# A change to a kernel

A Trainium2 kernel in Tile. Each change is traced through the code before it is run; then its result is given, and at the end why.

## The inputs

From the reference program:

~~~python
D_MODEL = 1024
BATCH = 1
SEQ = 256
DEPTH = 2
GRID_W = 64
CTX_LEN = 256
HEAD_DIM = 64
AXIS_DIM = HEAD_DIM // 2
ROPE_THETA = 10000.0
A_HEADS = 6
A_KV = 2
A_GROUP = A_HEADS // A_KV
C_HEADS = 6
C_KV = 2
C_GROUP = C_HEADS // C_KV
POOL_GROUPS = 4
POOL_CH = 64
POOL_WIDTH = POOL_GROUPS * POOL_CH
POOL_WINDOWS = (2, 4, 8, 16)
WINDOW = 128
Q_BLOCK = 128
BAND = Q_BLOCK + 2 * WINDOW
D_FF = 4 * D_MODEL
N_BRANCH = 3
A_QW = A_HEADS * HEAD_DIM
A_KVW = A_KV * HEAD_DIM
C_QW = C_HEADS * HEAD_DIM
C_KVW = C_KV * HEAD_DIM
IN_SPLITS = (A_QW, A_KVW, A_KVW, C_QW, C_KVW, C_KVW, POOL_WIDTH, D_MODEL, D_MODEL, D_MODEL)
IN_WIDTH = A_QW + 2 * A_KVW + C_QW + 2 * C_KVW + POOL_WIDTH + N_BRANCH * D_MODEL
EPS = 1e-6
NEG = -1e30
kernel_name = "hybrid_prefix_gqa_pool_window_block"
_drawn_inputs = setup_inputs
def setup_inputs(seed: int = 0) -> dict:
    key = jax.random.key(seed)
    ks = jax.random.split(key, 24)
    f32 = jnp.float32
    nrm = lambda k, shp, s: jax.random.normal(k, shp, f32) * s
    return {
        "x": nrm(ks[0], (BATCH, SEQ, D_MODEL), 1.0),
        "c": nrm(ks[1], (BATCH, D_MODEL), 1.0),
        "ctx": nrm(ks[2], (BATCH, CTX_LEN, D_MODEL), 1.0),
        "c_ctx": nrm(ks[3], (D_MODEL,), 1.0),
        "w_ada": nrm(ks[4], (DEPTH, D_MODEL, 6 * D_MODEL), 0.5 * D_MODEL ** -0.5),
        "b_ada": nrm(ks[5], (DEPTH, 6 * D_MODEL), 0.02),
        "norm1": 1.0 + nrm(ks[6], (DEPTH, D_MODEL), 0.1),
        "norm2": 1.0 + nrm(ks[7], (DEPTH, D_MODEL), 0.1),
        "w_in": nrm(ks[8], (DEPTH, D_MODEL, IN_WIDTH), D_MODEL ** -0.5),
        "q_norm_a": 1.0 + nrm(ks[9], (DEPTH, HEAD_DIM), 0.1),
        "k_norm_a": 1.0 + nrm(ks[10], (DEPTH, HEAD_DIM), 0.1),
        "q_norm_c": 1.0 + nrm(ks[11], (DEPTH, HEAD_DIM), 0.1),
        "k_norm_c": 1.0 + nrm(ks[12], (DEPTH, HEAD_DIM), 0.1),
        "sink_c": nrm(ks[13], (DEPTH, C_HEADS), 0.5),
        "w_pool": nrm(ks[14], (DEPTH, POOL_GROUPS, POOL_CH, POOL_CH), POOL_CH ** -0.5),
        "pool_scale": 1.0 + nrm(ks[15], (DEPTH, POOL_WIDTH), 0.1),
        "w_br_a": nrm(ks[16], (DEPTH, A_QW, D_MODEL), A_QW ** -0.5),
        "w_br_b": nrm(ks[17], (DEPTH, POOL_WIDTH, D_MODEL), POOL_WIDTH ** -0.5),
        "w_br_c": nrm(ks[18], (DEPTH, C_QW, D_MODEL), C_QW ** -0.5),
        "w_out": nrm(ks[19], (DEPTH, D_MODEL, D_MODEL), D_MODEL ** -0.5),
        "w_mlp1": nrm(ks[20], (DEPTH, D_MODEL, D_FF), D_MODEL ** -0.5),
        "w_mlp2": nrm(ks[21], (DEPTH, D_FF, D_MODEL), D_FF ** -0.5),
    }
def setup_inputs(seed=0):
    import zlib
    import numpy as np
    out = dict(_drawn_inputs(seed))
    spreads = {}
    factors = {'ctx': 3.212,
     'q_norm_a': 8.0,
     'k_norm_a': 8.0,
     'q_norm_c': 8.0,
     'k_norm_c': 8.0,
     'sink_c': 8.0,
     'pool_scale': 2.729}
    for name, (base, spread) in spreads.items():
        noise = np.random.default_rng([zlib.crc32(name.encode()), seed]).standard_normal(out[name].shape)
        drawn = base * np.exp(spread * noise) if base else spread * noise
        out[name] = __import__('jax').numpy.asarray(drawn.astype(out[name].dtype))
    for name, factor in factors.items():
        out[name] = (out[name] * factor).astype(out[name].dtype)
    return out
~~~

## The kernel

This version passes the check below. Parts that the changes do not touch are left out, as marked.

~~~python
from contextlib import ExitStack
import concourse.bass as bass
import concourse.tile as tile
from concourse import mybir
from concourse.masks import make_identity
from concourse._compat import with_exitstack
F32 = mybir.dt.float32
F32R = mybir.dt.float32r
AF = mybir.ActivationFunctionType
ALU = mybir.AluOpType
AX = mybir.AxisListType
PSUM = bass.MemoryType.PSUM
P = 128
D = 1024
KD = D // P
DEPTH = 2
NLAT, NCTX = 256, 256
HD = 64
NH, NKV, NG = 6, 2, 3
DFF = 4096
EPS = 1e-6
SCALE = HD ** -0.5
NEG = -1e30
POOL_WINDOWS = (2, 4, 8, 16)
W_STAGE_BUFS = 3
W_HL_BUFS = 4
B_BUFS = 70
ATT_LANES = 3
ADA_PAUSE = 0.3
STA_BUFS = 2
ADA_SLACK = 5.0
QK_SLACK = 2.0
ATT_SLACK = 0.5
PV_SLACK = 0.3
CHUNKS = (
# ... lines 36 to 39 left out
    def __init__(self):
        self.t = None
class _Engine:
    IN = ("in_", "in0", "in1", "scalar", "scalar1", "scalar2", "scale", "bias")
    def __init__(self, flow, eng, fixed, per):
        self._f, self._e, self._fixed, self._per = flow, eng, fixed, per
        self._gaps, self._end = [], 0.0
    def _place(self, at, cost):
        for i, (a, b) in enumerate(self._gaps):
            start = max(a, at)
            if start + cost <= b:
                self._gaps[i : i + 1] = [g for g in ((a, start), (start + cost, b)) if g[1] - g[0] > 0.05]
                return start
        start = max(self._end, at)
        if start - self._end > 0.05:
            self._gaps = [g for g in self._gaps if g[1] > self._f.now - 20] + [(self._end, start)]
        self._end = start + cost
        return start
# ... lines 58 to 85 left out
    def __init__(self, flow, eng):
        self._f, self._e = flow, eng
    def _step(self, out, lhsT, rhs, cost):
        f = self._f
        f.now = max(f.now, f.ready(lhsT, rhs)) + cost
        f.wrote(out, f.now + 0.2)
        f.used(f.now, lhsT, rhs)
    def matmul(self, out, lhsT, rhs, start, stop):
        size = 1
        for d in out.shape[1:]:
            size *= d
        self._step(out, lhsT, rhs, max(0.108, size / 2400))
        t = self._f.now
        got = self._e.matmul(out, lhsT, rhs, start=start, stop=stop)
        self._f.log.append((got, t))
        return got
    def transpose(self, out, in_, identity):
        self._step(out, in_, identity, 0.108)
        return self._e.transpose(out, in_, identity)
class _Flow:
    POW = 70.0
    def __init__(self):
        self.made = []
        self.log = []
        self.now = 0.0
        self.dma = 0.0
        self.threads = []
        self.count = 0
        self.times = {}
        self.uses = {}
        self.rings = {}
    @staticmethod
    def _blocks(ap):
        dims = [tuple(d) for d in ap.ap]
        c0 = ap.offset % dims[0][0] if dims[0][0] else 0
        c1 = c0 + sum((n - 1) * abs(st) for st, n in dims[1:])
        n = ap.tensor.name
        return [(n, b) for b in range(c0 // 128, c1 // 128 + 1)]
    def ready(self, *aps):
        return max([self.times.get(b, 0.0) for ap in aps for b in self._blocks(ap)], default=0.0)
    def wrote(self, ap, t):
        for b in self._blocks(ap):
            self.times[b] = max(t, self.times.get(b, 0.0))
    def used(self, t, *aps):
        for ap in aps:
            n = ap.tensor.name
            self.uses[n] = max(t, self.uses.get(n, 0.0))
    def ring(self, key, bufs, ap):
        r = self.rings.setdefault(key, [])
        if len(r) >= bufs:
            t = self.uses.get(r[-bufs], 0.0) + 0.1
            for b in self._blocks(ap):
                self.times[b] = t
        r.append(ap.tensor.name)
    def loaded(self, ap, nbytes):
        self.dma = max(self.dma, self.ready(ap) - 1.5) + nbytes / 360e3 + 0.05
        self.wrote(ap, self.dma + 1.9)
    def set(self, ev, *aps):
        ev.t = max(self.ready(*aps), 0.0) if aps else self.now
    def spawn(self, gen, prio):
        self.count += 1
        self.threads.append([prio, self.count, gen, self.now])
    def run(self):
        while self.threads:
            best, soon = None, None
            for th in self.threads:
                at = th[3].t if isinstance(th[3], _Event) else th[3]
                if at is None:
                    continue
                if at <= self.now:
                    if best is None or th[:2] < best[:2]:
                        best = th
                elif soon is None or at < soon:
                    soon = at
            if best is None:
                assert soon is not None, "threads wait for each other"
                self.now = soon
                continue
            try:
                got = next(best[2])
            except StopIteration:
                self.threads.remove(best)
                continue
            best[3] = self.now if got is None else got
P_NORM, P_ATT, P_SIDE, P_ADA, P_MAIN = 0, 1, 2, 4, 5
@with_exitstack
def kernel_body(ctx: ExitStack, tc: tile.TileContext, a: dict, out: bass.AP):
    nc = tc.nc
    fl = _Flow()
    V = _Engine(fl, nc.vector, 0.07, 1.04e-3)
    S = _Engine(fl, nc.scalar, 0.1, 0.83e-3)
    G = _Engine(fl, nc.gpsimd, 0.2, 2.2e-3)
    PE = _TensorEngine(fl, nc.tensor)
    cp = ctx.enter_context(tc.tile_pool(name="cp", bufs=1))
    wp = ctx.enter_context(tc.tile_pool(name="wp", bufs=W_STAGE_BUFS))
    bp = ctx.enter_context(tc.tile_pool(name="bp", bufs=B_BUFS))
    sp = ctx.enter_context(tc.tile_pool(name="sp", bufs=8))
    pp = ctx.enter_context(tc.tile_pool(name="pp", bufs=8, space=PSUM))
    uid = [0]
    def nm(s):
        uid[0] += 1
        return f"{s}_{uid[0]}"
    def big(dt=F32, s="b"):
        t = bp.tile([P, 512], dt, tag="b", name=nm(s))
        fl.made.append((fl.now, t.tensor.name))
        return t
    tmp = big
    def small(w, s="s", bufs=8):
        return sp.tile([P, w], F32, tag=s, name=nm(s), bufs=bufs)
    def bank(s="ps"):
        return pp.tile([P, 512], F32, tag="ps", name=nm(s))
    def const(shape, dt, s):
        return cp.tile(shape, dt, tag=s, name=s)
    def load(dst, src):
        size = 4
        for d in dst.shape:
            size *= d
        fl.loaded(dst, size) if dst.space == bass.MemoryType.SB else None
        nc.sync.dma_start(out=dst, in_=src)
    class Stream:
        def __init__(self):
            self.todo, self.staged, self.ready = [], [], []
        def plan(self, src, nk, ncol):
            self.todo.append((src, nk, ncol))
        def _stage(self):
            if self.todo and len(self.staged) < 2:
                src, nk, ncol = self.todo.pop(0)
                st = wp.tile([P, 2048], F32, tag="st", name=nm("st"))
                fl.ring("st", W_STAGE_BUFS, st)
                v = st[:, : nk * ncol].rearrange("p (k n) -> p k n", k=nk)
                load(v, src)
                self.staged.append((v, nk, ncol))
                return True
            return False
        def _split(self):
# ... lines 221 to 223 left out
            res = []
            step = max(1, 1024 // ncol)
            for k0 in range(0, nk, step):
                kk = min(step, nk - k0)
                hi = wp.tile([P, 1024], F32R, tag="wh", name=nm("wh"), bufs=W_HL_BUFS)
                lo = wp.tile([P, 1024], F32R, tag="wl", name=nm("wl"), bufs=W_HL_BUFS)
# ... lines 230 to 238 left out
        def next(self):
            if not self.ready:
                self._split()
            res = self.ready.pop(0)
            if not self.ready and (self.staged or self.todo):
                self._split()
            while self._stage():
                pass
            return res
    ws = Stream()
    def use(chunk):
        return fl.ready(*chunk[0])
    def split_keep(src, nk, ncol, res, ev):
        st = wp.tile([P, 2048], F32, tag="st", name=nm("st"))
        fl.ring("st", W_STAGE_BUFS, st)
        v = st[:, : nk * ncol].rearrange("p (k n) -> p k n", k=nk)
        load(v, src)
        yield fl.ready(v)
        for c in range(0, ncol, 512):
            row = []
            for k in range(nk):
                hi, lo = big(F32R, "kh"), big(F32R, "kl")
                yield from hilo_steps(v[:, k, c : c + 512], hi, lo)
                row.append((hi, lo))
            res.append(row)
        fl.set(ev, *[q for row in res for p in row for q in p])
    def mm3(ps, lh, rh, start, stop):
        PE.matmul(ps, lh[0], rh[0], start=start, stop=False)
        PE.matmul(ps, lh[0], rh[1], start=False, stop=False)
        PE.matmul(ps, lh[1], rh[0], start=False, stop=stop)
    def hilo(src, hi, lo):
        S.copy(out=hi, in_=src)
        V.tensor_tensor(out=lo, in0=src, in1=hi.bitcast(F32), op=ALU.subtract)
    def hilo_steps(src, hi, lo):
        S.copy(out=hi, in_=src)
        yield fl.ready(hi)
        V.tensor_tensor(out=lo, in0=src, in1=hi.bitcast(F32), op=ALU.subtract)
    class Pair:
        def __init__(self, hi=None, lo=None):
            self.hi, self.lo, self.ev = hi, lo, _Event()
        def done(self):
            fl.set(self.ev, self.hi, self.lo)
        def cols(self, c):
            return self.hi[:, c], self.lo[:, c]
    def late(ev):
        return ev.t is None or ev.t > fl.now
    NT = 4
    x = [[None, None] for _ in range(NT)]
    x_ev = [[_Event(), _Event()] for _ in range(NT)]
    def load_x(t):
        src = a["x"][0] if t < 2 else a["ctx"][0]
        r = (t % 2) * P
        for n in range(2):
            x[t][n] = big(s="x")
            load(x[t][n], src[r : r + P, n * 512 : (n + 1) * 512])
            fl.set(x_ev[t][n], x[t][n])
    s_raw = const([P, KD, 2], F32, "s_raw")
    load(s_raw, a["cc"])
    b_col = const([P, DEPTH, 48], F32, "b_col")
    n_col = const([P, DEPTH, 2, KD], F32, "n_col")
    s_th = const([P, KD, 2], F32, "s_th")
    s_col = const([P, KD, 2], F32, "s_col")
    S.activation(s_th, s_raw, AF.Tanh, scale=0.5)
    V.scalar_tensor_tensor(out=s_col, in0=s_th, scalar=1.0, in1=s_raw, op0=ALU.add, op1=ALU.mult)
    V.tensor_scalar(out=s_col, in0=s_col, scalar1=0.5, scalar2=None, op0=ALU.mult)
    s4 = const([P, KD, 4], F32R, "s4")
    hilo(s_col, s4[:, :, 0:2], s4[:, :, 2:4])
    s2 = const([P, KD, 4], F32, "s2")
    G.memset(s2, 0.0)
    V.tensor_copy(out=s2[:, :, 0:2], in_=s_col)
    ident = const([P, P], F32, "ident")
    make_identity(nc, ident)
    neg_half = const([P, 4], F32, "neg_half")
    G.memset(neg_half, -0.5)
    mods, AB, ab_ev = {}, {}, {}
    for l in range(DEPTH):
        mods[l] = const([P, 4, 2, KD], F32, f"mod{l}")
        for which in range(2):
            for v in range(2 if (l, which) != (DEPTH - 1, 1) else 1):
                AB[l, which, v] = (const([P, KD], F32, f"A{l}{which}{v}"), mods[l][:, 2 * which, v])
                ab_ev[l, which, v] = [_Event(), _Event()]
    def finish_mod(l, which, vec, half):
        m = mods[l]
        c = slice(half * 4, half * 4 + 4)
        V.scalar_tensor_tensor(out=AB[l, which, vec][0][:, c], in0=m[:, 2 * which + 1, vec, c], scalar=1.0, in1=n_col[:, l, which, c], op0=ALU.add, op1=ALU.mult)
        fl.set(ab_ev[l, which, vec][half], AB[l, which, vec][0][:, c])
    first_w = {}
    def load_first(j):
        first_w[j] = []
        for kk in range(KD):
            t = big(s="w0")
            load(t, a["wada"][0, j, kk // 4, :, kk % 4])
            first_w[j].append(t)
    def ada_first(half):
        l = 0
        for typ in range(2):
            j = 2 * typ + half
            ps = bank("ada")
            for kk in range(KD):
                w = first_w[j][kk]
                yield fl.ready(w)
                if kk % 2 == 0:
                    PE.matmul(ps[:4], s2[:, kk], w, start=(kk == 0), stop=False)
                else:
                    hi, lo = big(F32R, "wh0"), big(F32R, "wl0")
                    yield from hilo_steps(w, hi, lo)
                    yield fl.ready(hi, lo)
                    PE.matmul(ps[:4], s4[:, kk], hi, start=False, stop=False)
                    PE.matmul(ps[:4], s4[:, kk], lo, start=False, stop=(kk == KD - 1))
            yield fl.ready(ps[:4])
            row = tmp(s="arow")
            S.copy(out=row[:4], in_=ps[:4])
            yield fl.ready(row[:4])
            pt = bank("adat")
            for i in range(4):
                PE.transpose(pt[:, i * 4 : i * 4 + 4], row[:4, i * P : (i + 1) * P], ident[:4, :4])
            yield fl.ready(pt[:, :16])
            ev = small(16, "adaev", 2)
            V.tensor_copy(out=ev, in_=pt[:, :16])
            e3 = ev.rearrange("p (i v) -> p v i", v=4)
            dst = mods[l][:, typ, :, half * 4 : half * 4 + 4]
            V.tensor_tensor(out=dst, in0=e3[:, 0:2], in1=e3[:, 2:4], op=ALU.add)
            bc = b_col[:, l, typ * 8 + half * 4 : typ * 8 + half * 4 + 4].unsqueeze(1).to_broadcast([P, 2, 4])
            V.tensor_tensor(out=dst, in0=dst, in1=bc, op=ALU.add)
        for v in range(2):
            finish_mod(l, 0, v, half)
    def ada_acc(l, j, vecs, accs):
        def fetch(h):
            st = wp.tile([P, 2, 512], F32, tag="sta", name=nm("sta"), bufs=STA_BUFS)
            fl.ring("sta", STA_BUFS, st)
            load(st, a["wada"][l, j, h // 2, :, 2 * (h % 2) : 2 * (h % 2) + 2])
            return st
        nxt = fetch(0)
        for h in range(4):
            st = nxt
            if h < 3:
                nxt = fetch(h + 1)
# ... lines 376 to 378 left out
            for k in range(2):
                kk = 2 * h + k
                for acc, vec in zip(accs, vecs):
                    sc = s_col[:, kk, vec : vec + 1]
                    if kk == 0:
                        V.tensor_scalar(out=acc, in0=st[:, k], scalar1=sc, scalar2=None, op0=ALU.mult)
                    else:
                        V.scalar_tensor_tensor(out=acc, in0=st[:, k], scalar=sc, in1=acc, op0=ALU.mult, op1=ALU.add)
                yield fl.ready(*accs) + ADA_PAUSE
    def ada_cols(l, which, vecs):
        for half in range(2):
            for typ in range(2):
                idx = 3 * which + typ
                accs = []
                yield from ada_acc(l, idx * 2 + half, vecs, accs)
                yield fl.now + ADA_SLACK
                for acc, vec in zip(accs, vecs):
                    pt = bank("act")
                    for i in range(4):
                        PE.transpose(pt[:, i * P : (i + 1) * P], acc[:, i * P : (i + 1) * P], ident)
                    dst = mods[l][:, 2 * which + typ, vec, half * 4 : half * 4 + 4]
                    V.tensor_reduce(out=dst, in_=pt.rearrange("p (i q) -> p i q", i=4), axis=AX.X, op=ALU.add)
                    c0 = idx * 8 + half * 4
                    V.tensor_tensor(out=dst, in0=dst, in1=b_col[:, l, c0 : c0 + 4], op=ALU.add)
            for v in vecs:
                finish_mod(l, which, v, half)
    rows, rows_ev = {}, {}
    for l in range(DEPTH):
        for i in (2, 5):
            rows[l, i] = [[None, None], [None, None]]
            rows_ev[l, i] = _Event()
    def ada_rows(l, idx, vecs, ones, factor):
        for half in range(2):
            accs = []
            yield from ada_acc(l, idx * 2 + half, vecs, accs)
            hl = []
            for acc in accs:
                ah, al = tmp(F32R, "ach"), tmp(F32R, "acl")
                hilo(acc, ah, al)
                hl.append((ah, al))
            yield fl.ready(*[q for p in hl for q in p]) + ADA_SLACK
            for (ah, al), vec in zip(hl, vecs):
                ps = bank("ar")
                PE.matmul(ps, ones, ah, start=True, stop=False)
                PE.matmul(ps, ones, al, start=False, stop=True)
                g = big(s="grow")
                c0 = idx * D + half * 512
                load(g, a["b_ada"][l : l + 1, c0 : c0 + 512].to_broadcast([P, 512]))
                V.scalar_tensor_tensor(out=g, in0=g, scalar=factor, in1=ps, op0=ALU.mult, op1=ALU.add)
                rows[l, idx][vec][half] = g
        fl.set(rows_ev[l, idx], *[g for r in rows[l, idx] for g in r if g is not None])
    for t in range(NT):
        load_x(t)
    load(b_col, a["bcol"])
    load(n_col, a["ncol"])
    load_first(0)
    load_first(2)
    identr = const([P, P], F32R, "identr")
    S.copy(out=identr, in_=ident)
    ones = {}
    for f in (0.5, 1.0):
        of = tmp(s="ones")
        G.memset(of[:, :P], f)
        ones[f] = const([P, P], F32R, f"ones{f}")
        S.copy(out=ones[f], in_=of[:, :P])
    rope = const([P, 2, 2, HD], F32, "rope")
    gains = const([P, DEPTH, 4, HD], F32, "gains")
    negsink = const([P, DEPTH, NH], F32, "negsink")
    sink = const([P, DEPTH, NH], F32, "sink")
    mask = const([P, 2, P], F32R, "mask")
    icnt = const([P, 2, NLAT], F32, "icnt")
    pscale = const([P, DEPTH, 2], F32, "pscale")
    def constants():
        load(rope, a["rope"])
        load(gains, a["gains"].to_broadcast([P, DEPTH, 4, HD]))
        load(sink, a["sink"].to_broadcast([P, DEPTH, NH]))
        V.tensor_scalar(out=negsink, in0=sink, scalar1=-1.0, scalar2=None, op0=ALU.mult)
        mst = tmp(s="mst")
        load(mst[:, : 2 * P], a["mask"])
        S.copy(out=mask, in_=mst[:, : 2 * P].rearrange("p (b k) -> p b k", b=2))
        load(icnt, a["icnt"])
        load(pscale, a["pscale"])
    def rms_scale(ss, n, width):
        V.tensor_scalar(out=ss, in0=ss, scalar1=1.0 / width, scalar2=EPS, op0=ALU.mult, op1=ALU.add)
        yield fl.ready(ss)
        G.tensor_tensor(out=ss, in0=ss, in1=neg_half[:, :n], op=ALU.pow)
    class Normed:
        def __init__(self):
            self.t = [(big(F32R, "hh"), big(F32R, "hl")) for _ in range(KD)]
            self.ev = [[_Event() for _ in range(KD)] for _ in range(2)]
        def __getitem__(self, k):
            return self.t[k]
    def norm_tile(t, xh):
# ... lines 472 to 481 left out
        for n in range(2):
            h = tmp(s="xh")
            V.tensor_scalar(out=h, in0=x[t][n], scalar1=r, scalar2=None, op0=ALU.mult)
            xh[n] = h
        fl.set(xh[2], *xh[:2])
    def norm(l, which, stream, hT, early=False):
        xh = [[None, None, _Event()] for _ in range(2)]
        for i in range(2):
            fl.spawn(norm_tile(2 * stream + i, xh[i]), P_NORM)
        if not early:
            yield ab_ev[l, which, stream][1]
        for i in range(2):
            yield xh[i][2]
        for k2 in range(0, KD, 2):
            ps = bank("xT")
            for kk in range(2):
                k = k2 + kk
                for i in range(2):
                    c = (k % 4) * P
                    PE.transpose(ps[:, kk * 256 + i * P : kk * 256 + (i + 1) * P], xh[i][k // 4][:, c : c + P], ident)
            fl.spawn(mod_out(l, which, hT, stream, k2, ps, early), P_NORM)
            yield
    def mod_out(l, which, hT, stream, k2, ps, early):
        A, B = AB[l, which, stream]
# ... lines 506 to 508 left out
        if early:
            src = big(s="xT")
            V.tensor_copy(out=src, in_=ps)
            yield ab_ev[l, which, stream][k2 // 4]
        ts_ = []
        for kk in range(2):
            k = k2 + kk
            v = src[:, kk * 256 : (kk + 1) * 256]
            S.activation(hT[k][0][:, cols], v, AF.Identity, scale=A[:, k : k + 1], bias=B[:, k : k + 1])
            t = tmp(s="h32")
            V.tensor_scalar(out=t[:, :256], in0=v, scalar1=A[:, k : k + 1], scalar2=B[:, k : k + 1], op0=ALU.mult, op1=ALU.add)
            ts_.append(t)
        for kk in range(2):
            hi, lo = hT[k2 + kk]
            yield fl.ready(hi[:, cols], ts_[kk][:, :256])
            V.tensor_tensor(out=lo[:, cols], in0=ts_[kk][:, :256], in1=hi[:, cols].bitcast(F32), op=ALU.subtract)
            fl.set(hT.ev[stream][k2 + kk], hi[:, cols], lo[:, cols])
    QA, KA, QC, KC = 0, 1, 2, 3
    def plan_layer(l):
        last = l == DEPTH - 1
        for c in CHUNKS[l]:
            ws.plan(a["win"][l, c], KD, 256)
        for n in range(2):
            for kh in range(2):
                ws.plan(a["wout"][l, n, kh], 4, 512)
        nblk = 1 if last else 2
        nc1 = 16 // nblk
        ng = 8 // nblk
        for blk in range(nblk):
            for c in range(nc1):
                ws.plan(a["w1"][l, blk * nc1 + c], KD, 256)
            for n in range(2):
                for _ in range(2 if (blk == nblk - 1 and n == 1 and not last) else 1):
                    for g in range(ng):
                        ws.plan(a["w2"][l, n, blk * ng + g], 4, 512)
    def layer(l, hT, hT_next):
        last = l == DEPTH - 1
        NQ = NLAT if last else NLAT + NCTX
        q_tiles = range(2 if last else 4)
        streams = range(1 if last else 2)
        tabs = []
        for kind in range(4):
            tb = cp.tile([P, 2, 2, HD], F32, tag=f"tab{kind}", name=f"tab{kind}_{l}")
            gb = gains[:, l, kind].unsqueeze(1).unsqueeze(1).to_broadcast([P, 2, 2, HD])
            G.tensor_tensor(out=tb, in0=rope, in1=gb, op=ALU.mult)
            tabs.append(tb)
        qst, kkt, vt, evs = {}, {}, {}, {}
        for br in "AC":
            for h in range(NH):
                evs["q", br, h] = _Event()
            for h in range(NKV):
                evs["k", br, h] = _Event()
            evs["o", br] = _Event()
        evs["o", "B"] = _Event()
        att = {"A": [None] * 3, "B": [None] * 2, "C": [None] * 3}
        def qk_norm(ps, c0, nh, kind, t, hi, lo, ev):
            w = nh * HD
            src = ps[:, c0 : c0 + w]
            yield fl.ready(src)
            sq = tmp(s="sq")
            S.activation(sq[:, :w], src, AF.Square)
            r = small(4, "qr", 12)
            rv = r[:, :nh]
            yield fl.ready(sq[:, :w])
            V.tensor_reduce(out=rv, in_=sq[:, :w].rearrange("p (h d) -> p h d", h=nh), axis=AX.X, op=ALU.add)
            yield fl.ready(rv)
            yield from rms_scale(rv, nh, HD)
            yield fl.ready(rv)
            z = tmp(s="z")
            zv = z[:, :w].rearrange("p (h d) -> p h d", h=nh)
            V.tensor_tensor(out=zv, in0=src.rearrange("p (h d) -> p h d", h=nh), in1=rv.unsqueeze(2).to_broadcast([P, nh, HD]), op=ALU.mult)
            yield fl.ready(z[:, :w])
            y = tmp(s="y")
            yv = y[:, :w].rearrange("p (h d) -> p h d", h=nh)
            if t >= 2:
                V.tensor_tensor(out=yv, in0=zv, in1=gains[:, l, kind].unsqueeze(1).to_broadcast([P, nh, HD]), op=ALU.mult)
            else:
                y2 = y[:, :w].rearrange("p (h d e) -> p h d e", h=nh, e=2)
                ms = []
                for e in range(2):
                    m = tmp(s="m")
                    mv = m[:, :w].rearrange("p (h d) -> p h d", h=nh)
                    V.tensor_tensor(out=mv, in0=zv, in1=tabs[kind][:, e, t].unsqueeze(1).to_broadcast([P, nh, HD]), op=ALU.mult)
                    ms.append(m)
                for e in range(2):
                    m2 = ms[e][:, :w].rearrange("p (h d e) -> p h d e", h=nh, e=2)
                    V.tensor_tensor(out=y2[:, :, :, e], in0=m2[:, :, :, 0], in1=m2[:, :, :, 1], op=ALU.add)
            yield fl.ready(y[:, :w])
            if len(hi.shape) == 4:
                yv = yv.unsqueeze(2).to_broadcast([P, nh, 2, HD])
            S.copy(out=hi.bitcast(F32R), in_=yv)
            yield fl.ready(hi)
            V.tensor_tensor(out=lo, in0=yv, in1=hi, op=ALU.subtract)
            fl.set(ev, lo)
        def proj(tiles, w, first=False):
            banks = {}
# ... lines 605 to 618 left out
        def proj_kv(br, first=False):
            w = ws.next()
            yield use(w)
            kind = KA if br == "A" else KC
            v = big(F32R, "v0"), big(F32R, "v1")
            vt[br] = [q.rearrange("p (t f) -> p t f", t=4) for q in v]
            sts, wait = [], []
            def split_v(ps, t):
                yield fl.ready(ps[:, P:256])
                for h in range(NKV):
                    yield from hilo_steps(ps[:, P + h * HD : P + (h + 1) * HD], vt[br][h][:, t, :HD], vt[br][h][:, t, HD:])
            for got in proj(range(4), w, first):
                if not isinstance(got, tuple):
# ... lines 632 to 635 left out
                sts.append(st)
                wait.append(_Event())
                fl.spawn(qk_norm(ps, 0, NKV, kind, t, st[:, :, 0], st[:, :, 1], wait[-1]), P_SIDE)
                fl.spawn(split_v(ps, t), P_SIDE)
                yield
            def finish():
                for ev in wait:
                    yield ev
                yield fl.now + QK_SLACK
                for h in range(NKV):
                    pair = []
                    for hl in range(2):
                        pt = bank("kT")
                        for t in range(4):
                            PE.transpose(pt[:, t * P : (t + 1) * P], sts[t][:, h, hl].rearrange("p e d -> p (e d)"), ident)
                        kk = big(F32R, "kk")
                        S.copy(out=kk, in_=pt)
                        pair.append(kk)
                        yield
                    kkt[br, h] = pair
                    fl.set(evs["k", br, h], *pair)
            fl.spawn(finish(), P_SIDE)
        def proj_q(segs):
            w = ws.next()
            yield use(w)
            sts, wait = [], []
            for got in proj(q_tiles, w):
# ... lines 663 to 667 left out
                sts.append(st)
                for c0, nh, kind, br, h0 in segs:
                    s = st[:, c0 // HD : c0 // HD + nh]
                    wait.append(_Event())
                    fl.spawn(qk_norm(ps, c0, nh, kind, t, s[:, :, 0], s[:, :, 1], wait[-1]), P_SIDE)
                yield
            def finish():
                for ev in wait:
                    yield ev
                yield fl.now + QK_SLACK
                for c0, nh, kind, br, h0 in segs:
                    for i in range(nh):
                        pt = bank("qT")
                        for t in q_tiles:
                            PE.transpose(pt[:, t * P : (t + 1) * P], sts[t][:, c0 // HD + i].rearrange("p e d -> p (e d)"), ident)
                        q = big(F32R, "q")
                        S.copy(out=q[:, :NQ], in_=pt[:, :NQ])
                        qst[br, h0 + i] = q
                        fl.set(evs["q", br, h0 + i], q[:, :NQ])
                        yield
            fl.spawn(finish(), P_SIDE)
        running = [0]
        parts = {}
        def attend_unit(br, h, s):
# ... lines 692 to 714 left out
            if lat:
                for i in range(2):
                    yield fl.ready(sc_[i])
                    V.tensor_reduce(out=mx[:, i : i + 1], in_=sc_[i], axis=AX.X, op=ALU.max)
            else:
                yield fl.ready(sc_bank)
                V.tensor_reduce(out=mx, in_=sc_bank.rearrange("p (i k) -> p i k", i=2), axis=AX.X, op=ALU.max)
            yield fl.ready(mx)
            neg = small(2, "neg")
            den = small(2, "den")
            if br == "C":
                V.tensor_scalar(out=neg, in0=mx, scalar1=-SCALE, scalar2=negsink[:, l, h : h + 1], op0=ALU.mult, op1=ALU.min)
                yield fl.ready(neg)
                es = small(2, "es")
                V.tensor_scalar(out=es, in0=neg, scalar1=sink[:, l, h : h + 1], scalar2=None, op0=ALU.add)
            else:
                V.tensor_scalar(out=neg, in0=mx, scalar1=-SCALE, scalar2=None, op0=ALU.mult)
                yield fl.ready(neg)
            ps_ = []
# ... lines 734 to 762 left out
            for b in range(nb):
# ... lines 764 to 771 left out
                PE.matmul(po[:, :256], vs, pl[:, c], start=False, stop=(b == nb - 1))
            fl.spawn(attend_end(br, h, s, po), P_ATT)
        def attend_end(br, h, s, po):
            pr = h // 2
# ... lines 776 to 779 left out
            half = tmp(s="oh")
            r = (h % 2) * HD
            cols = slice(s * 256, s * 256 + 256)
            S.copy(out=half[:HD, :256], in_=po[HD:, :256])
            yield fl.ready(half[:HD, :256])
            V.tensor_tensor(out=o32[r : r + HD, cols], in0=po[:HD, :256], in1=half[:HD, :256], op=ALU.add)
            yield fl.ready(o32[:, cols])
            parts[br, pr][1] += 1
            if parts[br, pr][1] == 2 * len(streams):
                oh, ol = big(F32R, "oh"), big(F32R, "ol")
                yield from hilo_steps(o32[:, :NQ], oh[:, :NQ], ol[:, :NQ])
                att[br][pr] = (oh, ol)
                if all(q is not None for q in att[br]):
                    fl.set(evs["o", br], *[q[:, :NQ] for p in att[br] for q in p])
        def attend_lane(br, units):
            for h, s in units:
                yield from attend_unit(br, h, s)
        def attend(br):
            units = [(h, s) for h in range(NH) for s in streams]
            for i in range(ATT_LANES):
                fl.spawn(attend_lane(br, units[i::ATT_LANES]), P_ATT)
        def pool():
# ... lines 802 to 828 left out
            def mix(m, ps):
# ... lines 830 to 832 left out
                for s in streams:
                    wait.append(_Event())
                    fl.spawn(mix_stream(m, ps, s, pt, wait[-1]), P_SIDE)
                for ev in wait:
                    yield ev
# ... lines 838 to 852 left out
            for m in range(2):
                ps = bank("u")
                for k in range(KD):
                    wk = tuple(q[:, m * P : (m + 1) * P] for q in w[k])
                    mm3(ps[:, :NQ], wk, tuple(q[:, :NQ] for q in hT[k]), k == 0, k == KD - 1)
                    yield
                fl.spawn(mix(m, ps), P_SIDE)
        y = [None] * KD
        ys = []
        def branch(br, first, final):
# ... lines 863 to 865 left out
            def br_weights(q):
                if br == "B":
                    q = 0
                if q in wb:
                    return
                wb[q] = ([], _Event())
                if br == "B":
                    src, nk, ncol = a["wbr_b"][l], 2, 1024
                    wb[1] = wb[0]
                else:
                    src, nk, ncol = a["wbr_" + br.lower()][l, q], 3, 512
                fl.spawn(split_keep(src, nk, ncol, *wb[q]), P_SIDE)
            def project(m, th):
                br_weights(m // 4)
# ... lines 880 to 891 left out
                if final:
                    ys.append(Pair())
                fl.spawn(gated(m, th, pb), P_SIDE)
            def tanh(th, pg):
                yield fl.ready(pg[:, :NQ])
                th[0] = tmp(s="th")
                S.activation(th[0][:, :NQ], pg[:, :NQ], AF.Tanh, scale=0.5)
            def gated(m, th, pb):
                th = th[0]
                yield fl.ready(pb[:, :NQ], th[:, :NQ])
                if first:
                    y[m] = big(s="y")
                    V.scalar_tensor_tensor(out=y[m][:, :NQ], in0=th[:, :NQ], scalar=1.0, in1=pb[:, :NQ], op0=ALU.add, op1=ALU.mult)
                    return
                V.scalar_tensor_tensor(out=th[:, :NQ], in0=th[:, :NQ], scalar=1.0, in1=pb[:, :NQ], op0=ALU.add, op1=ALU.mult)
                yield fl.ready(th[:, :NQ])
                V.tensor_tensor(out=y[m][:, :NQ], in0=y[m][:, :NQ], in1=th[:, :NQ], op=ALU.add)
                if final:
                    yield fl.ready(y[m][:, :NQ])
                    yp = ys[m]
                    yp.hi, yp.lo = big(F32R, "yh")[:, :NQ], big(F32R, "yl")[:, :NQ]
                    yield from hilo_steps(y[m][:, :NQ], yp.hi, yp.lo)
                    yp.done()
            for c in range(4):
# ... lines 916 to 919 left out
                for i in range(2):
# ... lines 921 to 926 left out
                    th = [None]
                    fl.spawn(tanh(th, pg), P_SIDE)
                    pend.append((m, th))
                    while len(pend) > 1 and not late(ev):
                        yield from project(*pend.pop(0))
            if ev.t is None or ev.t > fl.now:
                yield ev
            for m, th in pend:
                yield from project(m, th)
        def to_residual(ps, t, n, idx):
            yield fl.ready(ps)
            yield rows_ev[l, idx]
            tm = tmp(s="res")
            V.tensor_tensor(out=tm, in0=rows[l, idx][t // 2][n], in1=ps, op=ALU.mult)
            yield fl.ready(tm)
            V.tensor_tensor(out=x[t][n], in0=x[t][n], in1=tm, op=ALU.add)
            fl.set(x_ev[t][n], x[t][n])
        def token_major(src, nch, n, groups, idx, again):
            ch = []
            for gi, g in enumerate(groups):
# ... lines 947 to 961 left out
                for t in g:
                    fl.spawn(to_residual(acc[t], t, n, idx), P_NORM)
        tg = [[0, 1], [2, 3]][: len(streams)]
        if l == 0:
# ... lines 966 to 990 left out
        for s in streams:
            fl.spawn(norm(l, 1, s, h2), P_NORM)
        for n in range(2):
            if last:
# ... lines 995 to 1000 left out
        for blk in range(nblk):
            at = []
            def relu2(ps):
                if last:
                    j = len(at) % 2
                    if j == 0:
                        relu2.pair = big(F32R, "ah"), big(F32R, "al")
                    at.append(Pair(*(q[:, j * 256 : j * 256 + 256] for q in relu2.pair)))
                else:
                    at.append(Pair())
                fl.spawn(relu2_steps(ps, at[-1]), P_SIDE)
            def relu2_steps(ps, p):
                yield fl.ready(ps[:, :NQ])
# ... lines 1014 to 1016 left out
                if p.hi is None:
                    p.hi, p.lo = big(F32R, "ah"), big(F32R, "al")
                S.activation(p.hi, r[:, :NQ], AF.Square)
                sq = tmp(s="sq32")
                V.tensor_tensor(out=sq[:, :NQ], in0=r[:, :NQ], in1=r[:, :NQ], op=ALU.mult)
                yield fl.ready(p.hi, sq[:, :NQ])
                V.tensor_tensor(out=p.lo, in0=sq[:, :NQ], in1=p.hi.bitcast(F32), op=ALU.subtract)
                p.done()
            def hidden(w, i, ps, cols, s=None):
                for k in range(KD):
                    for e in h2.ev[: len(streams)] if s is None else [h2.ev[s]]:
                        if late(e[k]):
                            yield e[k]
                    wk = tuple(q[:, i * P : (i + 1) * P] for q in w[k])
                    mm3(ps[:, cols], wk, tuple(q[:, cols] for q in h2[k]), k == 0, k == KD - 1)
                    yield
# ... lines 1033 to 1045 left out
                    for i in range(2):
                        yield from hidden(w2_[j], i, banks[2 * j + i], slice(256, 512), 1)
                        relu2(banks[2 * j + i])
                c = 2
            while c < nc1:
                w = ws.next()
                yield use(w)
                for i in range(2):
                    ps = bank("h1")
                    yield from hidden(w, i, ps, slice(0, NQ))
                    relu2(ps)
                c += 1
            fin = blk == nblk - 1
            if fin:
                for t in q_tiles:
                    for n in range(2):
                        x_ev[t][n].t = None
                if not last:
                    for s in range(2):
                        fl.spawn(norm(l + 1, 0, s, hT_next()), P_NORM)
            for n in range(2):
                split_groups = fin and n == 1 and not last
                yield from token_major(at, ng, n, tg if split_groups else [list(q_tiles)], 5, split_groups)
        for t in q_tiles:
            for n in range(2):
                yield x_ev[t][n]
    def ada_all():
        yield layer_started[0]
        yield from ada_rows(0, 2, (0, 1), ones[0.5], 0.5)
        yield from ada_cols(0, 1, (0, 1))
        yield from ada_rows(0, 5, (0, 1), ones[1.0], 1.0)
        yield from ada_cols(1, 0, (0, 1))
        yield from ada_cols(1, 1, (0,))
        yield from ada_rows(1, 2, (0,), ones[0.5], 0.5)
        yield from ada_rows(1, 5, (0,), ones[1.0], 1.0)
    layer_started = [_Event()]
    def main():
        nxt = []
        def hT_next():
            if not nxt:
                nxt.append(Normed())
            return nxt[0]
        yield from layer(0, h0, hT_next)
        yield from layer(1, nxt[0], None)
        for t in range(2):
            for n in range(2):
                load(out[0, t * P : (t + 1) * P, n * 512 : (n + 1) * 512], x[t][n])
    h0 = Normed()
    def start():
        for s in range(2):
            fl.spawn(norm(0, 0, s, h0, early=True), P_NORM)
        plan_layer(0)
        plan_layer(1)
        ws._stage()
        fl.spawn(ada_first(0), P_SIDE)
        for j in (1, 3):
            load_first(j)
        constants()
        fl.spawn(ada_first(1), P_SIDE)
        fl.set(layer_started[0])
        yield from main()
    fl.spawn(start(), P_MAIN)
    fl.spawn(ada_all(), P_ADA)
    fl.run()
    global FLOW
    FLOW = fl
def _layout(inp):
    import numpy as np
    f = np.float32
    A = {k: np.asarray(v) for k, v in inp.items()}
    r = {"x": A["x"], "ctx": A["ctx"], "b_ada": A["b_ada"]}
    r["cc"] = np.stack([A["c"][0], A["c_ctx"]], -1).reshape(KD, P, 2).transpose(1, 0, 2)
    r["bcol"] = A["b_ada"].reshape(DEPTH, 48, P).transpose(2, 0, 1)
    r["ncol"] = np.stack([A["norm1"], A["norm2"]], 1).reshape(DEPTH, 2, KD, P).transpose(3, 0, 1, 2)
    r["wada"] = A["w_ada"].reshape(DEPTH, 2, 4, P, 12, 512).transpose(0, 4, 1, 3, 2, 5)
    blocks = [3, 4, 0, 1, 2, 5, 8, 9, 6, 7] + list(range(10, 36))
    w = A["w_in"].reshape(DEPTH, KD, P, 36, P)[:, :, :, blocks]
    r["win"] = w.reshape(DEPTH, KD, P, 18, 256).transpose(0, 3, 2, 1, 4)
    r["gains"] = np.stack([A["q_norm_a"], A["k_norm_a"], A["q_norm_c"], A["k_norm_c"]], 1)[None]
    r["sink"] = A["sink_c"][None]
    wpl = np.zeros((DEPTH, P, 2, P), f)
    for g in range(4):
        m, o = g // 2, (g % 2) * HD
        wpl[:, o : o + HD, m, o : o + HD] = A["w_pool"][:, g]
    r["wpool"] = wpl
    r["pscale"] = A["pool_scale"].reshape(DEPTH, 2, P).transpose(2, 0, 1)
    for b in "ac":
        r["wbr_" + b] = A["w_br_" + b].reshape(DEPTH, 3, P, 2, 512).transpose(0, 3, 2, 1, 4)
    r["wbr_b"] = A["w_br_b"].reshape(DEPTH, 2, P, D).transpose(0, 2, 1, 3)
    r["wout"] = A["w_out"].reshape(DEPTH, 2, 4, P, 2, 512).transpose(0, 4, 1, 3, 2, 5)
    r["w1"] = A["w_mlp1"].reshape(DEPTH, KD, P, 16, 256).transpose(0, 3, 2, 1, 4)
    r["w2"] = A["w_mlp2"].reshape(DEPTH, 8, 4, P, 2, 512).transpose(0, 4, 1, 3, 2, 5)
    tok = np.arange(NLAT)
    inv = (f(1.0) / (f(10000.0) ** (np.arange(0, 32, 2, dtype=f) / f(32)))).astype(f)
    ang = np.concatenate([(tok // 64).astype(f)[:, None] * inv, (tok % 64).astype(f)[:, None] * inv], -1)
    cos, sin = np.cos(ang).astype(f), np.sin(ang).astype(f)
    t0 = np.stack([cos, -sin], -1).reshape(2, P, HD)
    t1 = np.stack([sin, cos], -1).reshape(2, P, HD)
    r["rope"] = np.stack([t0, t1], 0).transpose(2, 0, 1, 3)
    i, j = np.arange(P)[:, None], np.arange(P)[None, :]
    big = f(NEG / SCALE)
    r["mask"] = np.stack([np.where(j <= i, f(0), big), np.where(j >= i, f(0), big)], 1)
    cnt = np.stack([np.minimum(tok + w - w // 2, NLAT) - np.maximum(tok - w // 2, 0) for w in POOL_WINDOWS])
    ic = (f(1.0) / cnt.astype(f)).astype(f).reshape(2, 2, NLAT)
    r["icnt"] = np.repeat(ic, HD, axis=1).transpose(1, 0, 2)
    return {k: np.ascontiguousarray(v, dtype=f) for k, v in r.items()}
def kernel(**inputs):
# ... lines 1153 to 1157 left out
    for name, v in lay.items():
        arrays[f"in_{name}_dram"] = v
        args[name] = nc.dram_tensor(f"in_{name}_dram", v.shape, F32, kind="ExternalInput").ap()
    out = nc.dram_tensor("out_0_dram", (1, NLAT, D), F32, kind="ExternalOutput").ap()
    with tile.TileContext(nc) as tc:
        kernel_body(tc, args, out)
    r = _run(nc, [arrays], core_ids=[0])
    return r.results[0]["out_0_dram"]
~~~

## The check

Each version is built for the chip and then run in the instruction-level simulator with its race detector on. The run must end, and the outputs must be finite and agree with the reference within bounds. A version can fail by a data race, a semaphore race, a deadlock, NaN or inf, wrong values, a read of memory that it has not written, or a refusal by the build. The simulator fills memory that was never written with NaN and refuses most reads of bytes that still belong to an earlier tile. Tile gives a tile its slot at its first write; tiles of one tag take their slots in the order in which the code first writes them, while other ready work may be reordered; a deadlock over slots is found when the kernel is built.

## Change 1, to the kernel above

~~~diff
--- before.py
+++ after.py
@@ -322,21 +322,23 @@
         c = slice(half * 4, half * 4 + 4)
         V.scalar_tensor_tensor(out=AB[l, which, vec][0][:, c], in0=m[:, 2 * which + 1, vec, c], scalar=1.0, in1=n_col[:, l, which, c], op0=ALU.add, op1=ALU.mult)
         fl.set(ab_ev[l, which, vec][half], AB[l, which, vec][0][:, c])
-    first_w = {}
-    def load_first(j):
-        first_w[j] = []
-        for kk in range(KD):
-            t = big(s="w0")
-            load(t, a["wada"][0, j, kk // 4, :, kk % 4])
-            first_w[j].append(t)
+    first_w = {(j, kk): _Event() for j in range(4) for kk in range(KD)}
+    def load_first(js):
+        for j in js:
+            for kk in range(KD):
+                t = big(s="w0")
+                load(t, a["wada"][0, j, kk // 4, :, kk % 4])
+                fl.set(first_w[j, kk], t)
+                first_w[j, kk].tile = t
+                yield max(fl.dma - 4, fl.now)
     def ada_first(half):
         l = 0
         for typ in range(2):
             j = 2 * typ + half
             ps = bank("ada")
             for kk in range(KD):
-                w = first_w[j][kk]
-                yield fl.ready(w)
+                yield first_w[j, kk]
+                w = first_w[j, kk].tile
                 if kk % 2 == 0:
                     PE.matmul(ps[:4], s2[:, kk], w, start=(kk == 0), stop=False)
                 else:
@@ -431,8 +433,6 @@
         load_x(t)
     load(b_col, a["bcol"])
     load(n_col, a["ncol"])
-    load_first(0)
-    load_first(2)
     identr = const([P, P], F32R, "identr")
     S.copy(out=identr, in_=ident)
     ones = {}
@@ -547,11 +547,16 @@
         q_tiles = range(2 if last else 4)
         streams = range(1 if last else 2)
         tabs = []
-        for kind in range(4):
-            tb = cp.tile([P, 2, 2, HD], F32, tag=f"tab{kind}", name=f"tab{kind}_{l}")
-            gb = gains[:, l, kind].unsqueeze(1).unsqueeze(1).to_broadcast([P, 2, 2, HD])
-            G.tensor_tensor(out=tb, in0=rope, in1=gb, op=ALU.mult)
-            tabs.append(tb)
+        tabs_ev = _Event()
+        def make_tabs():
+            yield const_ev
+            for kind in range(4):
+                tb = cp.tile([P, 2, 2, HD], F32, tag=f"tab{kind}", name=f"tab{kind}_{l}")
+                gb = gains[:, l, kind].unsqueeze(1).unsqueeze(1).to_broadcast([P, 2, 2, HD])
+                G.tensor_tensor(out=tb, in0=rope, in1=gb, op=ALU.mult)
+                tabs.append(tb)
+            fl.set(tabs_ev)
+        fl.spawn(make_tabs(), P_SIDE)
         qst, kkt, vt, evs = {}, {}, {}, {}
         for br in "AC":
             for h in range(NH):
@@ -564,6 +569,7 @@
         def qk_norm(ps, c0, nh, kind, t, hi, lo, ev):
             w = nh * HD
             src = ps[:, c0 : c0 + w]
+            yield tabs_ev
             yield fl.ready(src)
             sq = tmp(s="sq")
             S.activation(sq[:, :w], src, AF.Square)
@@ -1079,6 +1085,7 @@
         yield from ada_rows(1, 2, (0,), ones[0.5], 0.5)
         yield from ada_rows(1, 5, (0,), ones[1.0], 1.0)
     layer_started = [_Event()]
+    const_ev = _Event()
     def main():
         nxt = []
         def hT_next():
@@ -1096,15 +1103,16 @@
             fl.spawn(norm(0, 0, s, h0, early=True), P_NORM)
         plan_layer(0)
         plan_layer(1)
+        fl.spawn(ada_first(0), P_SIDE)
+        fl.spawn(ada_first(1), P_SIDE)
+        yield from load_first((0, 2))
         ws._stage()
-        fl.spawn(ada_first(0), P_SIDE)
-        for j in (1, 3):
-            load_first(j)
+        fl.spawn(main(), P_MAIN)
+        yield from load_first((1, 3))
         constants()
-        fl.spawn(ada_first(1), P_SIDE)
+        fl.set(const_ev)
         fl.set(layer_started[0])
-        yield from main()
-    fl.spawn(start(), P_MAIN)
+    fl.spawn(start(), P_NORM)
     fl.spawn(ada_all(), P_ADA)
     fl.run()
     global FLOW
~~~

### Trace

1. Hunks in order.
- H1: `load_first` becomes a generator over `js`. `first_w` holds 32 events keyed `(j, kk)`, each carrying a `[128, 512]` fp32 tile of tag "b" (70 slots of 2 KiB per partition). `ada_first` waits on the event and takes `.tile`.
- H2: removes the early `load_first(0)` and `load_first(2)`.
- H3: the four `tab{kind}` GpSimd products (pool `cp`, bufs=1) move into the thread `make_tabs`, behind `const_ev`.
- H4: `qk_norm` yields `tabs_ev` first, while its PSUM bank (tag "ps", 8 slots) is live.
- H5: declares `const_ev`.
- H6: `start` spawns both `ada_first` threads, paces the loads, spawns `main`, calls `constants()` last, and runs at P_NORM. `layer_started[0]` is set after it.
No instruction gains a new operand, shape or engine. What changes is the trace order.

2. Is every `w0` tile written before its read? The `load`, `fl.set(first_w[j, kk], t)` and `.tile = t` run without a yield between them, and `run` skips a thread whose event has `t is None`. First trip: `ada_first(0)`, typ 0, j=0, kk=0, reads `wada[0,0,0,:,0]`. Middle: typ 1, j=2, kk=4, reads `wada[0,2,1,:,0]`. Last: `ada_first(1)`, j=3, kk=7, reads `wada[0,3,1,:,3]`. The loaded set (0,2),(1,3) covers `j = 2*typ+half` for all four cases, and each DMA is traced before its matmul or `hilo_steps`. `.tile` is set on a plain class whose printed `__init__` sets only `t`.

3. Simulated clock in `start`. `loaded` adds `nbytes/360e3 + 0.05`, so a 256 KiB tile costs 0.78. Eight x tiles give about 6.3 with the small loads. After j=0 `fl.dma` is about 12.5, and after j=2 about 18.8. `ws._stage()` adds 1 MiB, 2.96, giving about 21.7. `main` is spawned near now = 14.8 (`fl.dma - 4`). After j=1 the value is about 28 and after j=3 about 34.2, plus 2.96 for each stage that `main` issues in between. `constants()` is therefore traced near now = 30 to 40, and `main` runs for at least 15 units before it. In the old order `constants()` preceded `main()` entirely. That wait is the one the change removes.

4. Which constants can be read in that window? `constants()` writes `rope`, `gains`, `sink`, `negsink`, `mask`, `icnt` and `pscale`. Tile derives dependencies from trace order, so a read traced before the load would meet unwritten bytes.
- `rope` and `gains` in `make_tabs`: closed by `yield const_ev`, which is set after `constants()`.
- `tabs[kind]`, and `gains` in the `t >= 2` branch of `qk_norm`: closed by `yield tabs_ev`, which is set after all four appends.
- `negsink`, `sink` and `mask` in attention: `evs["q"...]` and `evs["k"...]` are set only in `finish`, after `for ev in wait: yield ev`, whose events `qk_norm` sets at its end. The operands `qst[br, h]` and `kkt[br, h]` do not exist earlier, so no score, and no printed `negsink` read after `fl.ready(mx)`, can precede `const_ev`.

5. Can `icnt` or `pscale` be read early? The printed code has no read of them, and the lines that use them sit in the left-out `pool`, `mix` and `mix_stream`. What is printed bounds the time. `mix(m, ps)` is spawned only after the loop `for k in range(KD): mm3(ps[:, :NQ], wk, ... hT[k] ...)`, which consumes all eight `hT[k]`. `hT[4..7]` are written in `mod_out` after `yield ab_ev[l, which, stream][k2 // 4]` with index 1. `finish_mod(0, 0, v, 1)` sets that event at the end of `ada_first(1)`, after `yield first_w[3, 7]`. That event has t = `fl.dma + 1.9`, while `start` resumes at `max(fl.dma - 4, fl.now)`. If now has already passed both, `start` wins on priority 0 against P_SIDE = 2. `constants()` has no yield, so it is traced whole before the last `ada_first(1)` matmul, and thus before `hT[4..7]` exist.

6. Does the new wait hold PSUM banks into a cycle? `qk_norm` is spawned on a bank that `proj` has handed out, and the normalisation needs the finished sum over k = 0..7. By step 5 that sum postdates `const_ev`. `make_tabs` (P_SIDE) becomes ready at `const_ev.t` and never yields again, so `tabs_ev` is set at about that time. A `qk_norm` thread spawned earlier would only sit idle, and `tabs_ev` depends on nothing but `start` finishing its loop. The flow's assert "threads wait for each other" is not reached. `const_ev` is defined before `fl.run()`, so the closure resolves.

7. Bank demand in the prologue. The early norm takes 2 × 4 "xT" banks, each copied out by `V.tensor_copy(out=src, in_=ps)` before the `ab_ev` wait. `ada_first(0)` holds one "ada" bank and briefly one "adat" bank. `ada_first(1)` names its bank at once, but the slot is taken at the first matmul, after `first_w[1, 0]`. The number of banks that `proj(..., first)` holds open is in left-out lines. With `range(4)` tiles, four of them plus two `ada` and two `adat` banks make 8, which equals the pool. Each "ada" group has its own tile with `start=(kk == 0)`. The Trainium skill (PSUM — Partial Sum Buffer) states that the first matmul clears the written-bits of its own bank only, so the interleaved groups stay independent.

8. Tag "b" slots. Before the change, all 32 `w0` tiles were first written before any consumer ran, alongside 8 x tiles, `ones` and `mst`. Now each `w0` is written later, and j=0 tiles are consumed while j=2 loads. Live together at most: 8 x, 16 `h0`, 8 "xT", 8 "xh", and up to 32 `w0` that drain as they arrive. The sum of separate peaks is 72, but "xh" dies at the transposes near the start, long before j=1 and j=3 load, so the overlap is below 70. Pool sizes are unchanged.

9. DMA queue neighbours. "st" loads from `ws.next()` can now sit on the sync queue ahead of the j=1 and j=3 loads. The question is whether one can block on a slot whose release needs those loads. An "st" slot is freed by the split into "wh"/"wl" (4 bufs each), and a 2048-wide chunk takes 2 of each. `next()` keeps one chunk handed out and one split ahead, 4 slots in all, and at most two staged, within 3 "st" slots. A further split needs the second `ws.next()`, which follows the first projection and so the last j=3 load. Part of `_split` is left out.

10. Layer 1 tabs. `const_ev.t` is long past, so `make_tabs` runs at the next scheduling point at P_SIDE. The tiles reuse tag `tab{kind}` (one slot), and the last reads of layer 0 were traced earlier, so Tile's release orders the overwrite. `qk_norm` of layer 1 waits on its own `tabs_ev`. The four products read DMA-written data and write separate tiles, so none reads another GpSimd result.

11. Weighing. No certain fault was found. The riskiest access is a read of `icnt` or `pscale` before the delayed `constants()`. It is closed by `yield first_w[j, kk]` for (3, 7), which gates `hT[4..7]`, together with the yield-free `constants()` at priority 0. The remaining risk is a slot deadlock on "ps" or "b" from the shifted interleaving, decided partly in left-out lines. The version is expected to pass.

Verdict before the run: it passes the check (chance of passing: 77 in 100).

### Result

The version passed the check.

## Why change 1 passed

A near version read memory that it had not written, or went out of bounds:

~~~text
RuntimeError: Attempt to read data for sbuf tensor rope_129 (id: 37) accessed memory that's uninitialized
~~~

From that version to this one:

~~~diff
--- before.py
+++ after.py
@@ -548,9 +548,14 @@
         streams = range(1 if last else 2)
         tabs = []
-        for kind in range(4):
-            tb = cp.tile([P, 2, 2, HD], F32, tag=f"tab{kind}", name=f"tab{kind}_{l}")
-            gb = gains[:, l, kind].unsqueeze(1).unsqueeze(1).to_broadcast([P, 2, 2, HD])
-            G.tensor_tensor(out=tb, in0=rope, in1=gb, op=ALU.mult)
-            tabs.append(tb)
+        tabs_ev = _Event()
+        def make_tabs():
+            yield const_ev
+            for kind in range(4):
+                tb = cp.tile([P, 2, 2, HD], F32, tag=f"tab{kind}", name=f"tab{kind}_{l}")
+                gb = gains[:, l, kind].unsqueeze(1).unsqueeze(1).to_broadcast([P, 2, 2, HD])
+                G.tensor_tensor(out=tb, in0=rope, in1=gb, op=ALU.mult)
+                tabs.append(tb)
+            fl.set(tabs_ev)
+        fl.spawn(make_tabs(), P_SIDE)
         qst, kkt, vt, evs = {}, {}, {}, {}
         for br in "AC":
@@ -565,4 +570,5 @@
             w = nh * HD
             src = ps[:, c0 : c0 + w]
+            yield tabs_ev
             yield fl.ready(src)
             sq = tmp(s="sq")
@@ -1080,4 +1086,5 @@
         yield from ada_rows(1, 5, (0,), ones[1.0], 1.0)
     layer_started = [_Event()]
+    const_ev = _Event()
     def main():
         nxt = []
@@ -1104,4 +1111,5 @@
         yield from load_first((1, 3))
         constants()
+        fl.set(const_ev)
         fl.set(layer_started[0])
     fl.spawn(start(), P_NORM)
~~~

The change moves `constants()` behind `fl.spawn(main(), P_MAIN)` and eight-tile groups of paced loads, so `layer` starts being traced while `rope` and `gains` have no load yet. Tile derives dependencies from the order in which the code issues accesses. A read traced before its write has nothing to wait on. This rule comes from the code's scheduling and is confirmed by the message.

The near version kept the table loop inline at the top of `layer`. `G.tensor_tensor(out=tb, in0=rope, in1=gb, op=ALU.mult)` was traced as soon as `main` first ran, during a yield of `load_first((1, 3))`, before `load(rope, a["rope"])`. The message names `rope_129` as uninitialized. It does not name the instruction. This product is the only printed reader of `rope`, and the diff that holds it behind `const_ev` removes the failure. In the original kernel the same loop was safe because `constants()` ran before `yield from main()`.

Here `yield const_ev` in `make_tabs` holds the four products until `fl.set(const_ev)`, which follows `constants()`. `yield tabs_ev` then keeps `qk_norm` from touching `tabs[kind]` or `gains` earlier. On a chip the near version would likely build tables from stale SBUF (not run). The pass is a simulator result only.

The trace in hindsight. Step 4 decided it: `yield const_ev` closes the early read of `rope`, the fault the near version met. The clock figures of step 3 are 0.2 to 0.3 too low. The eight x tiles cost 8 × 0.778 = 6.23, and the loads of `s_raw`, `b_col` and `n_col` add 0.07 + 0.19 + 0.10, so the start is 6.6, not 6.3. The later values are 12.8, 19.0, 22.0 after `ws._stage()`, 28.2 and 34.4, and `main` is spawned near 15.0. The window of at least 15 units stands. The count "live together at most" in step 8 is not an upper bound: it leaves out the tag "b" tiles `wh0`, `wl0`, `arow` and `h32`. Steps 5, 6, 7 and 9 rested partly on left-out lines (`pool`, `mix`, `proj`, `_split`); step 7 guessed four open banks. The result settles for this build that no slot deadlock arises on "ps", "b" or "st", and that the simulator saw no early read of `icnt` or `pscale`.

To carry over. When a change delays constant loads behind the spawn of the main thread in a trace-order scheduler, list every tile those loads write and find, for each reader, the event that keeps it traced after the load.
